# Deep-norm transformer layers with three mixed attention kinds and squared-ReLU MLP

A Trainium2 kernel in raw Bass, and a series of changes to it. Each change is traced through the code, then its result is given.

The kernel runs `DEPTH` layers over 256 tokens, held as two tiles of 128 rows in `y`, with weights streamed in chunks of eight units. The SP queue loads `raw`, the Scalar engine writes the rounded high half into the `w_hi` ring, the Vector engine writes the remainder as the low half, and TensorE sums three products per tile in a `pw` bank. Activations are transposed through the four `pa` slots and split the same way into `act_a` and `act_b`. Residual sums and layer norms update `y` in place, with Scalar centring, Vector applying the gain and GPSIMD adding the offset. Counting semaphores such as `lo_ready`, `unit_free`, `bank_full`, `a_ready`, `gained` and `x_ready` order the engines.

## The inputs

The reference program's inputs, by name, type and shape:

~~~text
x: float32 [1, 256, 2048]
w_in: float32 [2, 2048, 8336]
w_out: float32 [2, 2048, 2048]
lam_vecs: float32 [2, 4, 128]
a_norm_g: float32 [2, 256]
b_norm_g: float32 [2, 512]
c_norm_g: float32 [2, 512]
idx_k_norm_g: float32 [2, 128]
idx_k_norm_b: float32 [2, 128]
ln1_g: float32 [2, 2048]
ln1_b: float32 [2, 2048]
w_up: float32 [2, 2048, 8192]
w_down: float32 [2, 8192, 2048]
ln2_g: float32 [2, 2048]
ln2_b: float32 [2, 2048]
rel_bias: float32 [32, 8]
~~~

## The kernel

This version passes the check below. Parts that the changes do not touch are left out, as marked.

~~~python
import math
from contextlib import ExitStack
import concourse.bass as bass
import numpy as np
from concourse import mybir
F32 = mybir.dt.float32
F32R = mybir.dt.float32r
ALU = mybir.AluOpType
ACT = mybir.ActivationFunctionType
AX_X = mybir.AxisListType.X
P = 128
LN_EPS = 1e-5
RMS_EPS = 1e-5
NEG_INF = -1e30
TAKEN = -3e38
N_BUCKETS = 32
MAX_DISTANCE = 128
IDX_HEADS = 16
TOPK_CAP = 256
COLS = 512
PAIR = 2
RING = 4
WARM = 9
AHEAD = 2
def bucket_of(dist):
    half = N_BUCKETS // 2
    if dist < half:
        return max(dist, 0)
    f = np.float32
    large = half + int(f(np.log(f(dist) / f(half))) / f(math.log(MAX_DISTANCE / half)) * f(N_BUCKETS - half))
    return min(large, N_BUCKETS - 1)
def build(nc, x, w_in, w_out, lam_vecs, a_norm_g, b_norm_g, c_norm_g, idx_k_norm_g, idx_k_norm_b,
          ln1_g, ln1_b, w_up, w_down, ln2_g, ln2_b, rel_bias, out):
    _, SEQ, D = x.shape
    DEPTH, _, N_IN = w_in.shape
    D_FF = w_up.shape[2]
    HD = lam_vecs.shape[2]
    N_BIAS = rel_bias.shape[1]
    A_HEADS = D // 2 // (2 * HD)
    TOP_K = min(TOPK_CAP, SEQ // 4)
    SCALE = HD ** -0.5
    IDX_SCALE = IDX_HEADS ** -0.5 * HD ** -0.5
    ALPHA = (2 * DEPTH) ** 0.25
    LAM_INIT = [0.8 - 0.6 * math.exp(-0.3 * layer) for layer in range(DEPTH)]
    KT = D // P
    UNITS = KT // PAIR
    TT = SEQ // P
    HC = COLS // P
    LOAD = 4
    LOADS = KT // LOAD
# ... lines 51 to 53 left out
    A_Q, A_K, A_V, B_Q, B_K, B_V, C_Q, C_K, C_V, I_Q, I_K, I_W, END = at_
    assert END == N_IN
    KW = END - I_K
    IDX_CHUNKS = IDX_HEADS // HC
    KINDS = ["C", "A", "A", "B"]
    G = len(KINDS)
    MIX_ROWS = [3 * D // 4 // P, 0, D // 4 // P, D // 2 // P]
    PROJ = [("token", C_V, COLS), ("token", I_K, KW)] + [("feature", I_Q + i * COLS, COLS) for i in range(IDX_CHUNKS)]
    IKW, IDX0 = 1, 2
    QCH, KCH, VCH = [], [], []
# ... lines 64 to 70 left out
    SOFT = [KCH[g] + 1 for g in range(G)]
    N_PROJ = len(PROJ)
    N_OUT = D // COLS
    OUT0 = N_PROJ
    MLP0 = OUT0 + N_OUT
    QUARTERS = D_FF // D
    UPS = D // COLS
    Q_CHUNKS = UPS + N_OUT
    NC = MLP0 + QUARTERS * Q_CHUNKS
    LAST_OUT, LAST_DOWN = MLP0 - 1, NC - 1
    DOWN_LAST0 = NC - N_OUT
    ALL = DEPTH * NC
    KIND, WIDTH = [], []
# ... lines 84 to 88 left out
    CLOSING = [c % NC in (LAST_OUT, LAST_DOWN) for c in range(ALL)]
    OPENING = [c > 0 and c % NC in (0, MLP0) for c in range(ALL)]
# ... lines 91 to 99 left out
    FEATS = [sum(k == "feature" for k in KIND[:c]) for c in range(ALL)]
    UPS_BEFORE = [sum(KIND[d] == "feature" and d % NC >= MLP0 for d in range(c)) for c in range(ALL)]
    HID_L = QUARTERS * KT - (HC - TT)
    N_SOFT = (G - 1) * TT
    def x_count(e, t, j):
        return 2 * LOADS * e + (TT * j + t if e == 0 else LOADS * t + j) + 1
    def norm_count(n, t, j):
        return 2 * LOADS * n + LOADS * t + j + 1
    def hidden_count(layer, quarter, k):
        n = k + 1 if quarter > 0 else TT if k < HC else TT + k - HC + 1
        return layer * HID_L + (quarter * KT - (HC - TT) if quarter > 0 else 0) + n
    with ExitStack() as ctx:
        def sb(name, shape, dt=F32):
            return ctx.enter_context(nc.sbuf_tensor(name, shape, dt))
        def sem(name):
            return ctx.enter_context(nc.semaphore(name))
# ... lines 116 to 144 left out
        seed = sb("seed", [P, 4])
        seed_ln = sb("seed_ln", [P, 4])
        var = sb("var", [P, 4])
        step = sb("step", [P, 4])
        rstd = sb("rstd", [P, 4])
        nmr = sb("nmr", [P, TT])
        park = sb("park", [P, 4 * 256], F32R)
        sumsq = sb("sumsq", [P, 4])
        neg_max = sb("neg_max", [P, TT, HC])
        denom = sb("denom", [P, TT, HC])
        r_den = sb("r_den", [P, TT, HC])
        pw = ctx.enter_context(nc.psum_tensor("pw", [P, HC, COLS], F32))
        pa = ctx.enter_context(nc.psum_tensor("pa", [P, HC, COLS], F32))
        skew = nc.dram_tensor("skew", [P * N_BIAS, 3 * P], F32, kind="Internal").ap()
# ... lines 159 to 191 left out
        mix_ready = sem("mix_ready")
        rows_relu = sem("rows_relu")
        ht_ps = sem("ht_ps")
        hid_ready = sem("hid_ready")
        b_hi = sem("b_hi")
        b_ready = sem("b_ready")
        kidx_var = sem("kidx_var")
        kidx_seed = sem("kidx_seed")
        kidx_ready = sem("kidx_ready")
        kidx_ps = sem("kidx_ps")
        kidx_sb = sem("kidx_sb")
        idx_ps = sem("idx_ps")
        idx_relu = sem("idx_relu")
# ... lines 205 to 242 left out
        N_CONSTS = 4
        class Steps:
            def __init__(self, eng, semaphore):
                self.eng, self.sem, self.n = eng, semaphore, 0
            def did(self, ins):
                ins.then_inc(self.sem, 1)
                self.n += 1
            def wait(self):
                self.eng.wait_ge(self.sem, self.n)
        def unit_hi(c, u):
# ... lines 253 to 256 left out
            return w_hi[:, u % RING * PAIR:(u % RING + 1) * PAIR, 0:WIDTH[c]]
        def unit_lo(c, u):
            if CLOSING[c] and u < RING:
                return act_a[:, LOAD * u + PAIR:LOAD * (u + 1)].rearrange("p k a t -> p k (a t)")
            if OPENING[c] and u >= RING:
                return act_b[:, LOAD * (u - RING) + PAIR:LOAD * (u - RING + 1)].rearrange("p k a t -> p k (a t)")
            return w_lo[:, u % RING * PAIR:(u % RING + 1) * PAIR, 0:WIDTH[c]]
        def before_unit(c, u):
            if CLOSING[c]:
                if u < RING:
                    return (c - N_OUT if c % NC == LAST_OUT else c - N_OUT, UNITS - 1)
                return c - 1, u
            if OPENING[c] and u >= RING:
                return c - 1, UNITS - 1
            if u >= RING:
                return c, u - RING
            return c - 1, u if c > 0 and OPENING[c - 1] else u + RING
# ... lines 274 to 276 left out
        def _(sp):
            in_v = w_in.rearrange("l (k p) n -> l p k n", p=P)
            out_v = w_out.rearrange("l (k p) n -> l p k n", p=P)
            up_v = w_up.rearrange("l (k p) (q n) -> l q p k n", p=P, q=QUARTERS)
            down_v = w_down.rearrange("l (q k p) n -> l q p k n", p=P, q=QUARTERS)
            def load(c, s, src):
                if c > 0:
                    sp.wait_ge(lo_ready, (c - 1) * UNITS + LOAD // PAIR * (s + 1))
                nc.sync.dma_start(raw[:, LOAD * s:LOAD * (s + 1), 0:WIDTH[c]], src).then_inc(landed[s], 16)
            def load_gains(layer):
                if layer > 0:
                    sp.wait_ge(rows_ready, TT * G * layer)
                for dst, src in ((g_a, a_norm_g), (g_b, b_norm_g), (g_c, c_norm_g), (g_ik, idx_k_norm_g), (b_ik, idx_k_norm_b)):
                    nc.sync.dma_start(dst, src[layer:layer + 1, :].broadcast_to([P, src.shape[1]])).then_inc(gains_landed, 16)
                nc.sync.dma_start(lam_in, lam_vecs.rearrange("l m d -> l (m d)")[layer:layer + 1, :].broadcast_to([P, 4 * HD])) \
                    .then_inc(lam_landed, 16)
            _, col0, width0 = PROJ[0]
            for u in range(UNITS):
                if u % 2 == 0:
                    cols = slice(u // 2 * COLS, (u // 2 + 1) * COLS)
                    nc.sync.dma_start(y[:, :, cols], x_v[:, :, cols]).then_inc(x_landed[u // 2], 16)
                ks = slice(PAIR * u, PAIR * (u + 1))
                nc.sync.dma_start(raw[:, ks, :], in_v[0, :, ks, col0:col0 + width0]).then_inc(first_landed[u], 16)
            for layer in range(DEPTH):
                for c, (_, col, width) in enumerate(PROJ):
                    for s in range(LOADS):
                        if layer == 0 and c == 0:
                            continue
                        load(layer * NC + c, s, in_v[layer, :, LOAD * s:LOAD * (s + 1), col:col + width])
                    if layer == 0 and c == IKW:
                        load_gains(0)
                for n in range(N_OUT):
                    for s in range(LOADS):
                        k = MIX_ROWS[s]
                        load(layer * NC + OUT0 + n, s, out_v[layer, :, k:k + LOAD, n * COLS:(n + 1) * COLS])
                for quarter in range(QUARTERS):
                    for j in range(Q_CHUNKS):
                        w, n = (up_v, j) if j < UPS else (down_v, j - UPS)
                        for s in range(LOADS):
                            load(layer * NC + MLP0 + quarter * Q_CHUNKS + j, s,
                                 w[layer, quarter, :, LOAD * s:LOAD * (s + 1), n * COLS:(n + 1) * COLS])
                    if quarter == 0 and layer + 1 < DEPTH:
                        load_gains(layer + 1)
            out_x = out.rearrange("o (t p) n -> p (o t) n", p=P)
            for t in range(TT):
                for j in range(LOADS):
                    cols = slice(j * COLS, (j + 1) * COLS)
                    sp.wait_ge(out_ready[t][j], 1)
                    nc.sync.dma_start(out_x[:, t, cols], y[:, t, cols]).then_inc(stored, 16)
            sp.wait_ge(stored, 16 * LOADS * TT)
        @block.gpsimd
        def _(pool):
            n_step = 0
            def mask(dst, cols, compare, base, mult, step_, fill, init):
                nonlocal n_step
                nc.gpsimd.memset(dst, init).then_inc(pool_step, 1)
                n_step += 1
                pool.wait_ge(pool_step, n_step)
                return nc.gpsimd.affine_select(out=dst, in_=dst, compare_op=compare, fill=fill, base=base,
                                               pattern=[[step_, cols]], channel_multiplier=mult)
            mask(ident[:], P, ALU.is_equal, 0, 1, -1, 0.0, 1.0).then_inc(consts, 1)
            mask(later[:], P, ALU.is_gt, 0, 1, -1, 0.0, 1.0).then_inc(consts, 1)
            mask(below[:], P, ALU.is_gt, 0, -1, 1, 0.0, 1.0).then_inc(consts, 1)
            mask(causal[:], SEQ, ALU.is_ge, P, 1, -1, NEG_INF, 0.0).then_inc(consts, 1)
            table = score[:, 0:N_BUCKETS * N_BIAS]
            nc.gpsimd.dma_start(table, rel_bias.rearrange("(o b) h -> o (b h)", o=1).broadcast_to([P, N_BUCKETS * N_BIAS])) \
                .then_inc(setup_dma, 16)
            pool.wait_ge(setup_dma, 16)
            table_v = table.rearrange("p (b h) -> p h b", h=N_BIAS)
            by_j = [bucket_of(SEQ - 1 - j) for j in range(3 * P)]
            j0 = 0
            for j in range(1, 3 * P + 1):
                if j == 3 * P or by_j[j] != by_j[j0]:
                    b = by_j[j0]
                    last = nc.gpsimd.tensor_copy(vec[:, :, j0:j], table_v[:, :, b:b + 1].broadcast_to([P, N_BIAS, j - j0]))
                    j0 = j
            last.then_inc(pool_step, 1)
            n_step += 1
            pool.wait_ge(pool_step, n_step)
            nc.gpsimd.dma_start(skew.rearrange("(p h) j -> p h j", p=P), vec).then_inc(setup_dma, 16)
            pool.wait_ge(setup_dma, 32)
            nc.gpsimd.dma_start(bias[:], bass.AP(tensor=skew.tensor, offset=P - 1,
                                                 ap=[[N_BIAS * 3 * P - 1, P], [3 * P, N_BIAS], [1, SEQ]])).then_inc(setup_dma, 16)
            pool.wait_ge(setup_dma, 48)
            nc.gpsimd.affine_select(out=bias[:], in_=bias[:], compare_op=ALU.is_ge, fill=NEG_INF, base=P,
                                    pattern=[[0, N_BIAS], [-1, SEQ]], channel_multiplier=1).then_inc(bias_ready, 1)
            def load_ln(layer, g, b):
                for dst, src in ((ln_g, g), (ln_b, b)):
                    nc.gpsimd.dma_start(dst, src[layer:layer + 1, :].broadcast_to([P, D])).then_inc(ln_landed, 16)
            def add_offset(n, t, j, done):
                pool.wait_ge(gained, norm_count(n, t, j))
                cols = slice(j * COLS, (j + 1) * COLS)
                nc.gpsimd.tensor_tensor(y[:, t, cols], y[:, t, cols], ln_b[:, cols], ALU.add).then_inc(done, 1)
            for layer in range(DEPTH):
                pool.wait_ge(mix_ready, TT * G * (layer + 1))
                load_ln(layer, ln1_g, ln1_b)
                pool.wait_ge(ln_landed, 64 * layer + 32)
                for t in range(TT):
                    for j in range(LOADS):
                        add_offset(2 * layer, t, j, x_ready)
                pool.wait_ge(x_ready, norm_count(2 * layer, TT - 1, LOADS - 1))
                load_ln(layer, ln2_g, ln2_b)
                pool.wait_ge(ln_landed, 64 * layer + 64)
                for t in range(TT):
                    for j in range(LOADS):
                        if layer + 1 < DEPTH:
                            add_offset(2 * layer + 1, t, j, x_ready)
                        elif t == 0:
                            add_offset(2 * layer + 1, t, j, out_ready[t][j])
        @block.tensor
        def _(pe):
            def wait_bank(c, b):
                if USES[c][b] > 0:
                    pe.wait_ge(bank_free[b], USES[c][b])
            def feature_unit(c, u):
                hi, lo = unit_hi(c, u), unit_lo(c, u)
                pe.wait_ge(lo_ready, c * UNITS + u + 1)
                for n, b in enumerate(BANKS[c]):
                    if u == 0:
# ... lines 396 to 405 left out
                    if u == UNITS - 1:
                        last.then_inc(bank_full[b], 1)
                if u < UNITS - 1:
                    last.then_inc(unit_free, 1)
            def token_tile(c, u, t, src):
                hi, lo, width, b = unit_hi(c, u), unit_lo(c, u), WIDTH[c], BANKS[c][t]
                if u == 0:
                    wait_bank(c, b)
                for i in range(PAIR):
                    k = PAIR * u + i
                    x_hi, x_lo = src[:, k, 0, t * P:(t + 1) * P], src[:, k, 1, t * P:(t + 1) * P]
                    nc.tensor.matmul(pw[:, b, 0:width], x_hi, hi[:, i, :], start=(k == 0), stop=False)
                    nc.tensor.matmul(pw[:, b, 0:width], x_hi, lo[:, i, :], start=False, stop=False)
                    last = nc.tensor.matmul(pw[:, b, 0:width], x_lo, hi[:, i, :], start=False, stop=(k == KT - 1))
                if u == UNITS - 1:
                    last.then_inc(bank_full[b], 1)
                elif t == TT - 1:
                    last.then_inc(unit_free, 1)
            def token_unit(c, u, src):
                pe.wait_ge(lo_ready, c * UNITS + u + 1)
                for t in range(TT):
                    token_tile(c, u, t, src)
            def turn_x(e, t, j):
                slot = j
                if e == 0:
                    pe.wait_ge(x_landed[j], 16)
                    n = TT * j + t
                    slot = n % HC
                    if n >= HC:
                        pe.wait_ge(a_ready, n - HC + 1)
                else:
                    pe.wait_ge(x_ready, norm_count(e - 1, t, j))
                    if t > 0:
                        pe.wait_ge(a_ready, x_count(e, t - 1, j))
                for i in range(HC):
                    last = nc.tensor.transpose(pa[:, slot, i * P:(i + 1) * P],
                                               y[:, t, (HC * j + i) * P:(HC * j + i + 1) * P], ident[:])
                last.then_inc(xt_ps, 1)
            def turn_hidden(layer, t):
                pe.wait_ge(rows_relu, TT * layer + t + 1)
                for i in range(HC):
                    last = nc.tensor.transpose(pa[:, t, i * P:(i + 1) * P], hidden_rows[:, t, i * P:(i + 1) * P], ident[:])
                last.then_inc(ht_ps, 1)
            def taken(c):
                b = BANKS[c][-1]
                pe.wait_ge(bank_free[b], USES[c][b] + 1)
            def turn_k_idx(layer):
                pe.wait_ge(kidx_ready, layer + 1)
                for t in range(TT):
                    last = nc.tensor.transpose(pa[:, 3, t * P:(t + 1) * P], ikw[:, t, 0:HD], ident[:])
                last.then_inc(kidx_ps, 1)
# ... lines 457 to 544 left out
            def open_block(c, e):
                for t in range(TT):
                    for u in range(UNITS):
                        if t == 0:
                            pe.wait_ge(lo_ready, c * UNITS + u + 1)
                        if u % 2 == 0:
                            pe.wait_ge(a_ready, x_count(e, t, u // 2))
                        token_tile(c, u, t, act_a)
                        if t == 0:
# ... lines 554 to 561 left out
            def mixer(layer):
                for lc in range(MLP0):
                    c = layer * NC + lc
                    if OPENING[c]:
                        open_block(c, 2 * layer)
                        continue
                    if CLOSING[c]:
                        close_block(c, 2 * layer + 1)
                        continue
                    for u in range(UNITS):
                        if c == 0 and u % 2 == 0:
                            pe.wait_ge(a_ready, u + 2)
                        if lc == OUT0 and u % 2 == 0:
                            pe.wait_ge(mix_ready, TT * G * layer + u + 2)
                        if KIND[c] == "feature":
                            feature_unit(c, u)
                        elif c == 0:
                            pe.wait_ge(lo_ready, u + 1)
                            for t in range(TT):
                                token_tile(c, u, t, act_a)
                                if u == 0:
                                    turn_x(0, t, 1)
                        else:
                            token_unit(c, u, act_a if lc < OUT0 else act_b)
                        if c == 0 and u in (2, 4):
                            for t in range(TT):
                                turn_x(0, t, 1 + u // 2)
                        if (lc, u) == (IKW + 1, 4):
                            turn_k_idx(layer)
                        if IDX0 < lc <= IDX0 + IDX_CHUNKS and u == 1:
                            index_logits(layer, lc - 1 - IDX0)
                        for g in range(G):
                            v = SOFT[g]
                            if (lc, u) == (v + 1, 0) and KINDS[g] != "B":
                                turn_probs(layer, g)
                            if (lc, u) == (v + 1, 2):
                                attend(layer, g)
                            if (lc, u) == (v + 1, 4):
                                turn_rows(layer, g)
                            if (lc, u) == (v, 1):
                                scores(layer, g)
                            if KINDS[g] == "B" and (lc, u) == (v, 6):
                                log_after(layer)
            def mlp(layer):
                for quarter in range(QUARTERS):
                    for j in range(Q_CHUNKS):
                        c = layer * NC + MLP0 + quarter * Q_CHUNKS + j
                        if OPENING[c]:
                            open_block(c, 2 * layer + 1)
                            continue
                        if CLOSING[c]:
                            close_block(c, 2 * layer + 2)
                            continue
                        for u in range(UNITS):
                            if j < UPS:
                                feature_unit(c, u)
                                if (quarter, j, u) == (0, 1, 1):
                                    turn_hidden(layer, 1)
                                continue
                            if j == UPS:
                                pe.wait_ge(b_ready, hidden_count(layer, quarter, PAIR * u + 1))
                            token_unit(c, u, act_b)
            def warm(n):
                for _ in range(n):
                    nc.tensor.matmul(pa[:, HC - 1, 0:P], ones[:], ones[:], start=True, stop=True)
            pe.wait_ge(ones_set, 1)
            warm(WARM)
            pe.wait_ge(consts, 1)
            for t in range(TT):
                turn_x(0, t, 0)
            warm(WARM)
            for layer in range(DEPTH):
                mixer(layer)
                mlp(layer)
        @block.scalar
        def _(act):
            steps = Steps(act, act_step)
            nc.scalar.preload_act_table_set("natural_log_exp_and_others")
            def split_hi(c, u):
                if c == 0:
                    act.wait_ge(first_landed[u], 16)
                elif u % (LOAD // PAIR) == 0:
                    act.wait_ge(landed[u * PAIR // LOAD], 16 * c)
                before, v = before_unit(c, u)
                if before >= 0 and v < UNITS - 1:
                    act.wait_ge(unit_free, before * (UNITS - 1) + v + 1)
                elif before >= 0:
                    b = BANKS[before][-1]
                    act.wait_ge(bank_full[b], USES[before][b] + 1)
                nc.scalar.activation(unit_hi(c, u), raw[:, PAIR * u:PAIR * (u + 1), 0:WIDTH[c]], ACT.Copy) \
                    .then_inc(hi_ready, 1)
            def copy_halves(c):
                for n, b in enumerate(BANKS[c]):
                    act.wait_ge(bank_full[b], USES[c][b] + 1)
                    nc.scalar.activation(half[:, n, :], pw[:, b, SEQ:2 * SEQ], ACT.Copy).then_inc(half_copied, 1)
            def hidden_hi(c):
                k0 = HC * ((c % NC - MLP0) % Q_CHUNKS)
# ... lines 659 to 725 left out
            def take_rows(layer, g):
                for t in range(TT):
                    act.wait_ge(ot_ps, TT * (G * layer + g) + t + 1)
                    nc.scalar.activation(act_b[:, HC * g:HC * (g + 1), 0, t * P:(t + 1) * P],
                                         pa[:, 2 + t, :].rearrange("p (i t) -> p i t", i=HC), ACT.Copy).then_inc(mix_hi, 1)
            def norm_seed(n, t):
                act.wait_ge(var_ready, TT * n + t + 1)
                power(seed[:, t:t + 1], seed_ln[:, t:t + 1], mv[:, t, 1:2], 1.0).then_inc(ln_seed, 1)
            def centre(n, t, j):
                act.wait_ge(rstd_ready, TT * n + t + 1)
                piece = y[:, t, j * COLS:(j + 1) * COLS]
                nc.scalar.activation(piece, piece, ACT.Identity, bias=nmr[:, t:t + 1], scale=rstd[:, t:t + 1]) \
                    .then_inc(centred, 1)
# ... lines 739 to 744 left out
            def open_block(c, n):
# ... lines 746 to 750 left out
                take_x(e, 0, 1)
                split_hi(c, 3)
                take_x(e, 0, 2)
                split_hi(c, 4)
                take_x(e, 0, 3)
                split_hi(c, 5)
                norm_seed(n, 1)
                split_hi(c, 6)
                centre(n, 1, 0)
                split_hi(c, 7)
                for j in range(1, LOADS):
                    centre(n, 1, j)
                for j in range(2):
                    take_x(e, 1, j)
            def mixer(layer):
                for lc in range(MLP0):
                    c = layer * NC + lc
                    if OPENING[c]:
                        open_block(c, 2 * layer - 1)
                        continue
                    if CLOSING[c]:
                        close_block(c, 2 * layer)
                        continue
                    for u in range(UNITS):
                        if c == 0 and u == 0:
                            for t in range(TT):
                                take_x(0, t, 0)
                        split_hi(c, u)
                        if c == 0 and u in (1, 3, 5):
                            for t in range(TT):
                                take_x(0, t, (u + 1) // 2)
                        if OPENING[c - 1] and u < 2:
                            take_x(2 * layer, 1, 2 + u)
                        if u == AHEAD - 1 and lc > 0 and KIND[c - 1] == "feature":
                            copy_halves(c - 1)
                        if (lc, u) == (IKW + 1, 4):
                            act.wait_ge(kidx_var, layer + 1)
                            power(seed[:, 0:TT], seed_ln[:, 0:TT], mv[:, :, 1], 1.0).then_inc(kidx_seed, 1)
                        if (lc, u) == (IDX0 + 1, 0):
                            act.wait_ge(kidx_ps, layer + 1)
                            nc.scalar.activation(k_idx_t[:], pa[:, 3, 0:SEQ], ACT.Copy).then_inc(kidx_sb, 1)
                        if (lc, u) == (IDX0 + 1, 1):
                            act.wait_ge(lam_sum, layer + 1)
                            nc.scalar.activation(lam[:], lam[:], ACT.Exp).then_inc(lam_exp, 1)
                        if IDX0 < lc <= IDX0 + IDX_CHUNKS and u == 5:
                            if c == IDX0 + 1:
                                act.wait_ge(bias_ready, 1)
                            index_relu(layer, lc - 1 - IDX0)
                        for g in range(G):
                            v = SOFT[g]
                            if (lc, u) == (v + 1, 4) and KINDS[g] != "B":
                                copy_probs(layer, g)
                            if (lc, u) == (v + 1, 1) and KINDS[g] == "B":
                                stick_exp(layer)
                            if (lc, u) == (v + 1, 6):
                                square_sums(layer, g)
                            if (lc, u) == (v + 2, 0):
                                take_rows(layer, g)
                            if KINDS[g] != "B":
                                if (lc, u) == (v, 6):
                                    exps(layer, g, 0)
                                if (lc, u) == (v, 7):
                                    exps(layer, g, 1)
                            else:
                                if (lc, u) == (v, 5):
                                    stick_abs(layer)
                                if (lc, u) == (v, 6):
                                    stick_log1p(layer)
            def mlp(layer):
                for j in range(QUARTERS * Q_CHUNKS):
                    c = layer * NC + MLP0 + j
                    if OPENING[c]:
                        open_block(c, 2 * layer)
                        continue
                    if CLOSING[c]:
                        close_block(c, 2 * layer + 1)
                        continue
                    for u in range(UNITS):
                        split_hi(c, u)
                        if j == 1 and u < 2:
                            take_x(2 * layer + 1, 1, 2 + u)
                        if (j, u) == (1, 3):
                            turned_hidden_hi(layer, 0)
                        if (j, u) == (1, 5):
                            turned_hidden_hi(layer, 1)
                        if u == AHEAD - 1 and KIND[c - 1] == "feature":
                            copy_halves(c - 1)
                            hidden_hi(c - 1)
            for layer in range(DEPTH):
                mixer(layer)
                mlp(layer)
            n = 2 * DEPTH - 1
            norm_seed(n, 1)
        @block.vector
        def _(dve):
            steps = Steps(dve, dve_step)
            V = nc.vector
            def did(ins):
                steps.did(ins)
            def split_lo(c, u):
                dve.wait_ge(hi_ready, c * UNITS + u + 1)
                V.tensor_tensor(unit_lo(c, u), raw[:, PAIR * u:PAIR * (u + 1), 0:WIDTH[c]],
                                unit_hi(c, u).bitcast(F32), ALU.subtract).then_inc(lo_ready, 1)
            def full(c, b):
                dve.wait_ge(bank_full[b], USES[c][b] + 1)
            def add_halves(c, dst):
                for n, b in enumerate(BANKS[c]):
                    dve.wait_ge(half_copied, HC * FEATS[c] + n + 1)
                    V.tensor_tensor(dst[:, n, :], pw[:, b, 0:SEQ], half[:, n, :], ALU.add).then_inc(bank_free[b], 1)
            def take_values(c, t):
                b = BANKS[c][t]
                full(c, b)
                V.tensor_copy(v_r[:, t, :], pw[:, b, :]).then_inc(bank_free[b], 1)
            def take_hidden(c):
                k0 = HC * ((c % NC - MLP0) % Q_CHUNKS)
                layer, quarter = c // NC, (c % NC - MLP0) // Q_CHUNKS
                for n, b in enumerate(BANKS[c]):
                    dve.wait_ge(half_copied, HC * FEATS[c] + n + 1)
                    V.tensor_tensor(hidden[:, n, :], pw[:, b, 0:SEQ], half[:, n, :], ALU.add).then_inc(bank_free[b], 1)
                    dve.wait_ge(bank_free[b], USES[c][b] + 1)
                    V.scalar_tensor_tensor(out=hidden[:, n, :], in0=hidden[:, n, :], scalar=0.0, in1=hidden[:, n, :],
                                           op0=ALU.max, op1=ALU.mult).then_inc(hid_ready, 1)
# ... lines 873 to 877 left out
            def take_hidden_rows(c, t):
                b = BANKS[c][t]
                full(c, b)
                did(V.tensor_scalar(hidden_rows[:, t, :], pw[:, b, :], 0.0, None, ALU.max))
                steps.wait()
                V.tensor_tensor(hidden_rows[:, t, :], hidden_rows[:, t, :], pw[:, b, :], ALU.mult).then_inc(bank_free[b], 1)
                dve.wait_ge(bank_free[b], USES[c][b] + 1)
                dve.sem_inc(rows_relu, 1)
            def turned_hidden_lo(layer, t):
                dve.wait_ge(b_hi, HID_L * layer + t + 1)
                V.tensor_tensor(act_b[:, 0:HC, 1, t * P:(t + 1) * P], pa[:, t, :].rearrange("p (i t) -> p i t", i=HC),
                                act_b[:, 0:HC, 0, t * P:(t + 1) * P].bitcast(F32), ALU.subtract).then_inc(b_ready, 1)
            def add_to_y(c, n, t, with_stats):
                first = c % NC < MLP0 + Q_CHUNKS
                b = BANKS[c][t]
                full(c, b)
                piece = y[:, t, n * COLS:(n + 1) * COLS]
                if first:
                    V.scalar_tensor_tensor(out=piece, in0=piece, scalar=ALPHA, in1=pw[:, b, :], op0=ALU.mult, op1=ALU.add) \
                        .then_inc(bank_free[b], 1)
                else:
                    V.tensor_tensor(piece, piece, pw[:, b, :], ALU.add).then_inc(bank_free[b], 1)
                if with_stats:
                    dve.wait_ge(bank_free[b], USES[c][b] + 1)
                    did(V.bn_stats(stats[:, t, n, :], piece))
            def take_x_lo(e, t, j):
                dve.wait_ge(a_hi, x_count(e, t, j))
                slot = (TT * j + t) % HC if e == 0 else j
                V.tensor_tensor(act_a[:, HC * j:HC * (j + 1), 1, t * P:(t + 1) * P],
# ... lines 907 to 909 left out
            def refine(lo, hi, src, scale, eps_value):
                did(V.tensor_scalar(var[:, lo:hi], src, scale, eps_value, ALU.mult, ALU.add))
                did(V.tensor_tensor(step[:, lo:hi], seed[:, lo:hi], seed[:, lo:hi], ALU.mult))
                steps.wait()
                did(V.tensor_tensor(step[:, lo:hi], step[:, lo:hi], var[:, lo:hi], ALU.mult))
                steps.wait()
                did(V.tensor_scalar(step[:, lo:hi], step[:, lo:hi], -0.5, 1.5, ALU.mult, ALU.add))
                steps.wait()
                did(V.tensor_tensor(rstd[:, lo:hi], step[:, lo:hi], seed[:, lo:hi], ALU.mult))
                steps.wait()
            def aggregate(t):
                steps.wait()
                V.bn_aggr(mv[:, t, :], stats[:, t, :, :].rearrange("p a b -> p (a b)")).then_inc(var_ready, 1)
            def scales(n, t):
                dve.wait_ge(ln_seed, TT * n + t + 1)
                refine(t, t + 1, mv[:, t, 1:2], 1.0, LN_EPS)
                V.scalar_tensor_tensor(out=nmr[:, t:t + 1], in0=mv[:, t, 0:1], scalar=-1.0, in1=rstd[:, t:t + 1],
                                       op0=ALU.mult, op1=ALU.mult).then_inc(rstd_ready, 1)
            def gain(n, t, j):
                cols = slice(j * COLS, (j + 1) * COLS)
                dve.wait_ge(ln_landed, 32 * (n + 1))
                dve.wait_ge(centred, norm_count(n, t, j))
                V.tensor_tensor(y[:, t, cols], y[:, t, cols], ln_g[:, cols], ALU.mult).then_inc(gained, 1)
            def last_gain(n, t, j):
                cols = slice(j * COLS, (j + 1) * COLS)
                dve.wait_ge(var_ready, TT * n + t + 1)
                V.scalar_tensor_tensor(out=y[:, t, cols], in0=y[:, t, cols], scalar=mv[:, t, 0:1], in1=ln_g[:, cols],
                                       op0=ALU.subtract, op1=ALU.mult).then_inc(gained, 1)
            def last_offset(n, t, j):
                cols = slice(j * COLS, (j + 1) * COLS)
                dve.wait_ge(gained, norm_count(n, t, j))
                V.scalar_tensor_tensor(out=y[:, t, cols], in0=y[:, t, cols], scalar=rstd[:, t:t + 1], in1=ln_b[:, cols],
                                       op0=ALU.mult, op1=ALU.add).then_inc(out_ready[t][j], 1)
            def lambda_sums(layer):
                dve.wait_ge(lam_landed, 16 * (layer + 1))
                did(V.tensor_tensor(lam_products, lam_pairs[:, :, 0, :], lam_pairs[:, :, 1, :], ALU.mult))
                steps.wait()
                V.tensor_reduce(lam[:], lam_products, AX_X, ALU.add).then_inc(lam_sum, 1)
            def lambda_value(layer):
                dve.wait_ge(lam_exp, layer + 1)
                did(V.tensor_scalar(neg_lam[:], lam[:, 1:2], lam[:, 0:1], neg_init[:, layer:layer + 1],
                                    ALU.subtract, ALU.add))
            def take_ikw(c):
                for t in range(TT):
                    b = BANKS[c][t]
                    full(c, b)
                    V.tensor_copy(ikw[:, t, :], pw[:, b, 0:KW]).then_inc(bank_free[b], 1)
                    dve.wait_ge(bank_free[b], USES[c][b] + 1)
                    did(V.bn_stats(stats[:, t, 0, :], ikw[:, t, 0:HD]))
                steps.wait()
                for t in range(TT):
                    last = V.bn_aggr(mv[:, t, :], stats[:, t, 0, :])
                last.then_inc(kidx_var, 1)
            def norm_k_idx(layer):
# ... lines 964 to 969 left out
                did(V.tensor_scalar(ikw[:, :, HD:KW], ikw[:, :, HD:KW], IDX_SCALE, None, ALU.mult))
                steps.wait()
                for t in range(TT):
                    did(V.tensor_tensor(ikw[:, t, 0:HD], ikw[:, t, 0:HD], g_ik, ALU.mult))
                steps.wait()
                for t in range(TT):
                    last = V.tensor_tensor(ikw[:, t, 0:HD], ikw[:, t, 0:HD], b_ik, ALU.add)
# ... lines 977 to 1131 left out
            def mixer(layer):
                for lc in range(MLP0):
# ... lines 1134 to 1140 left out
                    for u in range(UNITS):
# ... lines 1142 to 1152 left out
                        if u == AHEAD - 1 and lc > 0:
                            if lc - 1 == IKW:
                                take_ikw(c - 1)
                            elif KIND[c - 1] == "feature":
                                add_halves(c - 1, k_t if lc - 1 in KCH else q_t)
                            elif lc - 1 < OUT0:
                                for t in range(TT):
                                    take_values(c - 1, t)
                            else:
                                for t in range(TT):
                                    add_to_y(c - 1, lc - 1 - OUT0, t, True)
                        if (lc, u) == (IKW + 1, 5):
                            norm_k_idx(layer)
                        if (lc, u) == (IKW + 1, 6):
                            lambda_sums(layer)
                        if (lc, u) == (IKW + 2, 4):
# ... lines 1169 to 1201 left out
            def mlp(layer):
                for j in range(QUARTERS * Q_CHUNKS):
                    c = layer * NC + MLP0 + j
                    if OPENING[c]:
                        open_block(c, 2 * layer)
                        continue
                    if CLOSING[c]:
                        close_block(c, 2 * layer + 1)
                        continue
                    for u in range(UNITS):
                        split_lo(c, u)
                        if j == 1:
                            if u < 2:
                                take_x_lo(2 * layer + 1, 1, 2 + u)
                            if u == 2:
                                take_hidden_rows(c - 1, 0)
                            if u == 3:
                                take_hidden_rows(c - 1, 1)
                                turned_hidden_lo(layer, 0)
                            if u == 5:
                                turned_hidden_lo(layer, 1)
                        elif u == AHEAD - 1 and KIND[c - 1] == "feature":
                            take_hidden(c - 1)
                        elif u == AHEAD - 1:
                            n = j % Q_CHUNKS - 1 - UPS if j % Q_CHUNKS else N_OUT - 1
                            for t in range(TT):
                                add_to_y(c - 1, n, t, j > (QUARTERS - 1) * Q_CHUNKS + UPS)
            V.memset(ones[:], 1.0).then_inc(ones_set, 1)
            did(V.memset(eps[:], LN_EPS))
            for layer in range(DEPTH):
                did(V.memset(one_less[:, layer:layer + 1], 1.0 - LAM_INIT[layer]))
                did(V.memset(neg_init[:, layer:layer + 1], -LAM_INIT[layer]))
            steps.wait()
            dve.wait_ge(consts, N_CONSTS)
            for layer in range(DEPTH):
                mixer(layer)
                mlp(layer)
            n = 2 * DEPTH - 1
            add_to_y(ALL - 1, N_OUT - 1, 1, True)
            aggregate(1)
            last_gain(n, 1, 0)
            last_gain(n, 1, 1)
            scales(n, 1)
            for j in range(LOADS):
                last_offset(n, 1, j)
                if j + 2 < LOADS:
                    last_gain(n, 1, j + 2)
_INS = ['x', 'w_in', 'w_out', 'lam_vecs', 'a_norm_g', 'b_norm_g', 'c_norm_g', 'idx_k_norm_g', 'idx_k_norm_b',
        'ln1_g', 'ln1_b', 'w_up', 'w_down', 'ln2_g', 'ln2_b', 'rel_bias']
def kernel(**inputs):
    import numpy as _np
    import concourse.bacc as _bacc
    from concourse import mybir as _mybir
# ... lines 1255 to 1257 left out
    for name in _INS:
        a = _np.ascontiguousarray(inputs[name])
        arrays[f"in_{name}_dram"] = a
        args.append(nc.dram_tensor(f"in_{name}_dram", a.shape, _mybir.dt.from_np(a.dtype), kind="ExternalInput").ap())
    shape = inputs['x'].shape
    args.append(nc.dram_tensor("out_0_dram", shape, _mybir.dt.from_np(_np.dtype('float32')), kind="ExternalOutput").ap())
# ... lines 1264 to 1267 left out
~~~

## The check

Each version is built for the chip and then run in the instruction-level simulator with its race detector on. The run must end, and the outputs must be finite and agree with the reference within bounds. A version can fail by a data race (a PSUM bank conflict among them), a semaphore race, a deadlock, NaN or inf, wrong values, a read of memory that it has not written, or a refusal by the build. The simulator fills memory that was never written with NaN and refuses most reads of bytes that still belong to an earlier tile.

## Change 1, to the kernel above

~~~diff
--- before.py
+++ after.py
@@ -148,7 +148,6 @@
         step = sb("step", [P, 4])
         rstd = sb("rstd", [P, 4])
         nmr = sb("nmr", [P, TT])
-        park = sb("park", [P, 4 * 256], F32R)
         sumsq = sb("sumsq", [P, 4])
         neg_max = sb("neg_max", [P, TT, HC])
         denom = sb("denom", [P, TT, HC])
@@ -260,6 +259,8 @@
                 return act_a[:, LOAD * u + PAIR:LOAD * (u + 1)].rearrange("p k a t -> p k (a t)")
             if OPENING[c] and u >= RING:
                 return act_b[:, LOAD * (u - RING) + PAIR:LOAD * (u - RING + 1)].rearrange("p k a t -> p k (a t)")
+            if c % NC == IKW:
+                return w_hi[:, u % RING * PAIR:(u % RING + 1) * PAIR, KW:2 * KW]
             return w_lo[:, u % RING * PAIR:(u % RING + 1) * PAIR, 0:WIDTH[c]]
         def before_unit(c, u):
             if CLOSING[c]:
@@ -303,7 +304,7 @@
                         if layer == 0 and c == 0:
                             continue
                         load(layer * NC + c, s, in_v[layer, :, LOAD * s:LOAD * (s + 1), col:col + width])
-                    if layer == 0 and c == IKW:
+                    if layer == 0 and c == IDX0:
                         load_gains(0)
                 for n in range(N_OUT):
                     for s in range(LOADS):
@@ -421,6 +422,22 @@
                     last.then_inc(bank_full[b], 1)
                 elif t == TT - 1:
                     last.then_inc(unit_free, 1)
+            def ikw_unit(c, u):
+                pe.wait_ge(lo_ready, c * UNITS + u + 1)
+                for t in range(TT):
+                    b = BANKS[c][t]
+                    if u == 0:
+                        wait_bank(c, b)
+                    for i in range(PAIR):
+                        k = PAIR * u + i
+                        both = w_hi[:, u % RING * PAIR + i, 0:2 * KW]
+                        nc.tensor.matmul(pw[:, b, 0:2 * KW], act_a[:, k, 0, t * P:(t + 1) * P], both, start=(k == 0), stop=False)
+                        last = nc.tensor.matmul(pw[:, b, 0:KW], act_a[:, k, 1, t * P:(t + 1) * P], both[:, 0:KW],
+                                                start=False, stop=(k == KT - 1))
+                    if u == UNITS - 1:
+                        last.then_inc(bank_full[b], 1)
+                    elif t == TT - 1:
+                        last.then_inc(unit_free, 1)
             def token_unit(c, u, src):
                 pe.wait_ge(lo_ready, c * UNITS + u + 1)
                 for t in range(TT):
@@ -581,6 +598,8 @@
                                 token_tile(c, u, t, act_a)
                                 if u == 0:
                                     turn_x(0, t, 1)
+                        elif lc == IKW:
+                            ikw_unit(c, u)
                         else:
                             token_unit(c, u, act_a if lc < OUT0 else act_b)
                         if c == 0 and u in (2, 4):
@@ -953,7 +972,9 @@
                 for t in range(TT):
                     b = BANKS[c][t]
                     full(c, b)
-                    V.tensor_copy(ikw[:, t, :], pw[:, b, 0:KW]).then_inc(bank_free[b], 1)
+                    did(V.tensor_copy(ikw[:, t, :], pw[:, b, KW:2 * KW]))
+                    steps.wait()
+                    V.tensor_tensor(ikw[:, t, :], ikw[:, t, :], pw[:, b, 0:KW], ALU.add).then_inc(bank_free[b], 1)
                     dve.wait_ge(bank_free[b], USES[c][b] + 1)
                     did(V.bn_stats(stats[:, t, 0, :], ikw[:, t, 0:HD]))
                 steps.wait()
~~~

The change keeps the `IKW` chunk's low weights in `w_hi` columns `KW:2*KW`, multiplies both halves at once, adds them in `take_ikw`, moves `load_gains(0)` later and deletes `park`. Two things are to be checked: whether `split_lo` writes those columns only after their previous readers finish, and whether both column ranges of the `pw` bank hold complete sums when `take_ikw` reads them.

`split_lo(c, u)` waits for `hi_ready`, raised by `split_hi(c, u)`, which has waited for the ring slot's previous unit from `before_unit`: in layer 0 that is unit `u + 4` of chunk 0 while `u` is below 4, then unit `u - 4` of chunk 1. The signal, `unit_free` or for unit 7 `bank_full`, sits on that unit's last matmul, also in `ikw_unit`. PE finishes matmuls in order, so all reads of the slot, columns `KW:2*KW` included, are over before the write.

With 128 key columns and 16 index weights `KW` is 144, so `both` fills 288 of a bank's 512 columns. Only its matmul at `k == 0` carries `start`; later ones add, and the Trainium skill's PSUM page gives the last flag no effect. Columns 0:144 sum both products with `hi`, and 144:288 sum `x_hi` with `lo`. `full` awaits unit 7's last matmul; `steps.wait()` orders copy before addition. `load_gains(0)` follows a wait for `lo_ready` 16, met by `split_lo(1, 7)`, before `norm_k_idx` in chunk 2. The sums are complete.

Verdict: it passes the check.

Result: the version passed the check.

## Change 2, to the kernel above

~~~diff
--- before.py
+++ after.py
@@ -20,7 +20,7 @@
 COLS = 512
 PAIR = 2
 RING = 4
-WARM = 9
+WARM = 20
 AHEAD = 2
 def bucket_of(dist):
     half = N_BUCKETS // 2
@@ -148,7 +148,6 @@
         step = sb("step", [P, 4])
         rstd = sb("rstd", [P, 4])
         nmr = sb("nmr", [P, TT])
-        park = sb("park", [P, 4 * 256], F32R)
         sumsq = sb("sumsq", [P, 4])
         neg_max = sb("neg_max", [P, TT, HC])
         denom = sb("denom", [P, TT, HC])
@@ -195,6 +194,7 @@
         hid_ready = sem("hid_ready")
         b_hi = sem("b_hi")
         b_ready = sem("b_ready")
+        y_scaled = sem("y_scaled")
         kidx_var = sem("kidx_var")
         kidx_seed = sem("kidx_seed")
         kidx_ready = sem("kidx_ready")
@@ -363,10 +363,15 @@
             def load_ln(layer, g, b):
                 for dst, src in ((ln_g, g), (ln_b, b)):
                     nc.gpsimd.dma_start(dst, src[layer:layer + 1, :].broadcast_to([P, D])).then_inc(ln_landed, 16)
+            def scale_y(e, t):
+                pool.wait_ge(xt_ps, x_count(e, t, LOADS - 1))
+                nc.gpsimd.tensor_scalar(y[:, t, :], y[:, t, :], ALPHA, 1.0, ALU.mult, ALU.mult).then_inc(y_scaled, 1)
             def add_offset(n, t, j, done):
                 pool.wait_ge(gained, norm_count(n, t, j))
                 cols = slice(j * COLS, (j + 1) * COLS)
                 nc.gpsimd.tensor_tensor(y[:, t, cols], y[:, t, cols], ln_b[:, cols], ALU.add).then_inc(done, 1)
+            for t in range(TT):
+                scale_y(0, t)
             for layer in range(DEPTH):
                 pool.wait_ge(mix_ready, TT * G * (layer + 1))
                 load_ln(layer, ln1_g, ln1_b)
@@ -374,6 +379,7 @@
                 for t in range(TT):
                     for j in range(LOADS):
                         add_offset(2 * layer, t, j, x_ready)
+                    scale_y(2 * layer + 1, t)
                 pool.wait_ge(x_ready, norm_count(2 * layer, TT - 1, LOADS - 1))
                 load_ln(layer, ln2_g, ln2_b)
                 pool.wait_ge(ln_landed, 64 * layer + 64)
@@ -381,8 +387,10 @@
                     for j in range(LOADS):
                         if layer + 1 < DEPTH:
                             add_offset(2 * layer + 1, t, j, x_ready)
-                        elif t == 0:
+                        elif t == 0 or j % 2 == 0:
                             add_offset(2 * layer + 1, t, j, out_ready[t][j])
+                    if layer + 1 < DEPTH:
+                        scale_y(2 * layer + 2, t)
         @block.tensor
         def _(pe):
             def wait_bank(c, b):
@@ -841,6 +849,8 @@
                 mlp(layer)
             n = 2 * DEPTH - 1
             norm_seed(n, 1)
+            for j in range(LOADS):
+                centre(n, 1, j)
         @block.vector
         def _(dve):
             steps = Steps(dve, dve_step)
@@ -888,15 +898,10 @@
                 V.tensor_tensor(act_b[:, 0:HC, 1, t * P:(t + 1) * P], pa[:, t, :].rearrange("p (i t) -> p i t", i=HC),
                                 act_b[:, 0:HC, 0, t * P:(t + 1) * P].bitcast(F32), ALU.subtract).then_inc(b_ready, 1)
             def add_to_y(c, n, t, with_stats):
-                first = c % NC < MLP0 + Q_CHUNKS
                 b = BANKS[c][t]
                 full(c, b)
                 piece = y[:, t, n * COLS:(n + 1) * COLS]
-                if first:
-                    V.scalar_tensor_tensor(out=piece, in0=piece, scalar=ALPHA, in1=pw[:, b, :], op0=ALU.mult, op1=ALU.add) \
-                        .then_inc(bank_free[b], 1)
-                else:
-                    V.tensor_tensor(piece, piece, pw[:, b, :], ALU.add).then_inc(bank_free[b], 1)
+                V.tensor_tensor(piece, piece, pw[:, b, :], ALU.add).then_inc(bank_free[b], 1)
                 if with_stats:
                     dve.wait_ge(bank_free[b], USES[c][b] + 1)
                     did(V.bn_stats(stats[:, t, n, :], piece))
@@ -930,16 +935,10 @@
                 dve.wait_ge(ln_landed, 32 * (n + 1))
                 dve.wait_ge(centred, norm_count(n, t, j))
                 V.tensor_tensor(y[:, t, cols], y[:, t, cols], ln_g[:, cols], ALU.mult).then_inc(gained, 1)
-            def last_gain(n, t, j):
-                cols = slice(j * COLS, (j + 1) * COLS)
-                dve.wait_ge(var_ready, TT * n + t + 1)
-                V.scalar_tensor_tensor(out=y[:, t, cols], in0=y[:, t, cols], scalar=mv[:, t, 0:1], in1=ln_g[:, cols],
-                                       op0=ALU.subtract, op1=ALU.mult).then_inc(gained, 1)
             def last_offset(n, t, j):
                 cols = slice(j * COLS, (j + 1) * COLS)
                 dve.wait_ge(gained, norm_count(n, t, j))
-                V.scalar_tensor_tensor(out=y[:, t, cols], in0=y[:, t, cols], scalar=rstd[:, t:t + 1], in1=ln_b[:, cols],
-                                       op0=ALU.mult, op1=ALU.add).then_inc(out_ready[t][j], 1)
+                V.tensor_tensor(y[:, t, cols], y[:, t, cols], ln_b[:, cols], ALU.add).then_inc(out_ready[t][j], 1)
             def lambda_sums(layer):
                 dve.wait_ge(lam_landed, 16 * (layer + 1))
                 did(V.tensor_tensor(lam_products, lam_pairs[:, :, 0, :], lam_pairs[:, :, 1, :], ALU.mult))
@@ -1159,6 +1158,8 @@
                                 for t in range(TT):
                                     take_values(c - 1, t)
                             else:
+                                if lc - 1 == OUT0:
+                                    dve.wait_ge(y_scaled, TT * (2 * layer + 1))
                                 for t in range(TT):
                                     add_to_y(c - 1, lc - 1 - OUT0, t, True)
                         if (lc, u) == (IKW + 1, 5):
@@ -1224,6 +1225,8 @@
                             take_hidden(c - 1)
                         elif u == AHEAD - 1:
                             n = j % Q_CHUNKS - 1 - UPS if j % Q_CHUNKS else N_OUT - 1
+                            if j == UPS + 1:
+                                dve.wait_ge(y_scaled, TT * (2 * layer + 2))
                             for t in range(TT):
                                 add_to_y(c - 1, n, t, j > (QUARTERS - 1) * Q_CHUNKS + UPS)
             V.memset(ones[:], 1.0).then_inc(ones_set, 1)
@@ -1239,13 +1242,11 @@
             n = 2 * DEPTH - 1
             add_to_y(ALL - 1, N_OUT - 1, 1, True)
             aggregate(1)
-            last_gain(n, 1, 0)
-            last_gain(n, 1, 1)
             scales(n, 1)
             for j in range(LOADS):
-                last_offset(n, 1, j)
-                if j + 2 < LOADS:
-                    last_gain(n, 1, j + 2)
+                gain(n, 1, j)
+                if j % 2 == 1:
+                    last_offset(n, 1, j)
 _INS = ['x', 'w_in', 'w_out', 'lam_vecs', 'a_norm_g', 'b_norm_g', 'c_norm_g', 'idx_k_norm_g', 'idx_k_norm_b',
         'ln1_g', 'ln1_b', 'w_up', 'w_down', 'ln2_g', 'ln2_b', 'rel_bias']
 def kernel(**inputs):
~~~

The change scales `y` by `ALPHA` on GPSIMD instead of in `add_to_y`, reworks the final normalization of tile 1, raises `WARM` and deletes `park`. Two things are to be checked: whether `xt_ps` and `y_scaled` place each scaling after the tile's last transpose and before its first `add_to_y`, and whether `centre`, `gain`, `add_offset` and `last_offset` finish every closing column once, in order.

`scale_y(0, t)` waits for `xt_ps` 7 + t, the count of tile t's piece `j` 3; for later `e` it waits for 8e + 4t + 4, the tile's fourth transpose. `y_scaled` rises by 2 per `e`. Vector waits for `TT * (2 * layer + 1)` before adding chunk `OUT0`, the total through `e = 2 * layer`, and for `TT * (2 * layer + 2)` at `j == UPS + 1`, before the first down chunk. `turn_x(e, 0, 3)` needs `x_ready` 8(e - 1) + 4, which tile 0's four `add_offset` calls supply before GPSIMD waits to scale. Each scaling stands between last transpose and first addition.

For `n = 2 * DEPTH - 1`, `aggregate(1)` feeds `norm_seed`, that feeds `scales`, and its `rstd_ready` releases `centre`. Column j then raises `centred` to 8n + 5 + j, `gain` awaits exactly that, and `gained` takes the same count. GPSIMD offsets columns 0 and 2 after it, Vector columns 1 and 3, and each raises its own `out_ready[1][j]` once. Both warm-up runs precede slot 3's first transpose in PE order. Every closing column is finished once.

Verdict: it passes the check.

Result: the version passed the check.

## Change 3, to the kernel above

~~~diff
--- before.py
+++ after.py
@@ -754,7 +754,6 @@
                 split_hi(c, 4)
                 take_x(e, 0, 3)
                 split_hi(c, 5)
-                norm_seed(n, 1)
                 split_hi(c, 6)
                 centre(n, 1, 0)
                 split_hi(c, 7)
@@ -840,7 +839,8 @@
                 mixer(layer)
                 mlp(layer)
             n = 2 * DEPTH - 1
-            norm_seed(n, 1)
+            for j in range(LOADS):
+                centre(n, 1, j)
         @block.vector
         def _(dve):
             steps = Steps(dve, dve_step)
~~~

The change removes `norm_seed(n, 1)` from the Scalar engine's `open_block` and from its tail, where four `centre(n, 1, j)` calls take its place. Two things are to be checked: whether `ln_seed` still reaches the count that `scales(n, 1)` awaits before raising `rstd_ready`, and whether the tail's `centre` accesses to `y` are ordered against `last_gain` and `last_offset` and leave the intended values.

Each `norm_seed` raises `ln_seed` once, and `scales(n, t)` waits for `TT * n + t + 1`, so with `TT` 2 every norm needs a raise for tile 0 and one for tile 1. The diff deletes tile 1's raise from `open_block`. In layer 0's MLP opening `n` is 0: tile 0 brings `ln_seed` to 1, and `scales(0, 1)` on Vector waits for 2. Scalar goes on to `centre(0, 1, 0)` and waits for `rstd_ready` 2, which that same `scales` call raises. The next seed belongs to a later norm, behind this `centre` in Scalar's program. Vector therefore never raises `gained` to 5, GPSIMD's `add_offset(0, 1, 0)` stays waiting for it, and PE's `turn_x(1, 1, 0)` lacks `x_ready` 5.

The tail holds a second fault. `last_gain` and `last_offset` already apply mean, gain, `rstd` and offset, while the four new `centre` calls wait only for `rstd_ready`, so, if the seeds were restored, they would touch the same `y` columns unordered against `last_offset` and scale twice. That is norm `2 * DEPTH - 1`; norm 0 stops all engines first, in a deadlock.

Verdict: it deadlocks.

Result: the version deadlocked.

~~~text
DeadlockException: Deadlock detected!
simulate(): machine quiescent with 23 timeline(s) still parked — deadlock:
  core 0 I-1005: parked on SemWait { wait: SyncWait { sync_type: semaphore, id: 178, ant_name: Some("gained"), wait_mode: sem_ge_imm, wait_value: Some(5), wait_reg: None }, receive_overhead_ns: 35 }
  core 0 I-1007: parked on DeviceAcquire { device: Engine { engine: Pool, component: WAIT_STAGE }, role: OTHER, parts: DeviceParts { mask: 65535, mode: 0 } }
  core 0 I-1009: parked on DeviceAcquire { device: Engine { engine: Pool, component: WAIT_STAGE }, role: OTHER, parts: DeviceParts { mask: 65535, mode: 0 } }
  core 0 I-1011: parked on DeviceAcquire { device: Engine { engine: Pool, component: WAIT_STAGE }, role: OTHER, parts: DeviceParts { mask: 65535, mode: 0 } }
[cut]
~~~
